# A change to a kernel

A Trainium2 kernel in raw Bass. Each change is traced through the code before it is run; then its result is given, and at the end why.

## The inputs

From the reference program:

~~~python
D_MODEL = 1024
BATCH = 1
SEQ = 4096
DEPTH = 1
D_MIX = D_MODEL
POOL_WIDTH = D_MIX // 2
RWKV_WIDTH = D_MIX - POOL_WIDTH
POOL_WINDOWS = (2, 4, 8, 16)
POOL_GROUPS = len(POOL_WINDOWS)
POOL_GROUP_DIM = POOL_WIDTH // POOL_GROUPS
RWKV_HEAD_DIM = 64
RWKV_HEADS = RWKV_WIDTH // RWKV_HEAD_DIM
DECAY_LORA = 64
ICLR_LORA = 64
GN_EPS = 64e-5
NORM_EPS = 1e-6
OFF_POOL_V = 0
OFF_POOL_G = OFF_POOL_V + POOL_WIDTH
OFF_R = OFF_POOL_G + POOL_WIDTH
OFF_K = OFF_R + RWKV_WIDTH
OFF_V = OFF_K + RWKV_WIDTH
OFF_WD = OFF_V + RWKV_WIDTH
OFF_AD = OFF_WD + DECAY_LORA
OFF_RG = OFF_AD + ICLR_LORA
D_IN_PROJ = OFF_RG + RWKV_WIDTH
SHIFT_COLS = OFF_RG - OFF_R
kernel_name = "hymba_pool_rwkv7_hybrid"
_drawn_inputs = setup_inputs
def setup_inputs(seed: int = 0) -> dict:
    key = jax.random.key(seed)
    ks = jax.random.split(key, 24)
    f = jnp.float32
    L = DEPTH
    nrm = lambda k, shp, sc: jax.random.normal(k, shp, f) * sc
    return {
        "x": jax.random.normal(ks[0], (BATCH, SEQ, D_MODEL), f),
        "c": jax.random.normal(ks[1], (BATCH, D_MODEL), f),
        "w_ada": nrm(ks[2], (L, D_MODEL, 3 * D_MODEL), D_MODEL ** -0.5),
        "b_ada": nrm(ks[3], (L, 3 * D_MODEL), 0.01),
        "norm_gain": 1.0 + nrm(ks[4], (L, D_MODEL), 0.05),
        "w_in": nrm(ks[5], (L, D_MODEL, D_IN_PROJ), D_MODEL ** -0.5),
        "pool_w": nrm(ks[6], (L, POOL_GROUPS, POOL_GROUP_DIM, POOL_GROUP_DIM), POOL_GROUP_DIM ** -0.5),
        "pool_scale": 1.0 + nrm(ks[7], (L, POOL_WIDTH), 0.1),
        "mu": jax.random.uniform(ks[8], (L, SHIFT_COLS), f),
        "w0": jax.random.uniform(ks[9], (L, RWKV_WIDTH), f, minval=-6.0, maxval=1.0),
        "w_lora_up": nrm(ks[10], (L, DECAY_LORA, RWKV_WIDTH), 0.1 * DECAY_LORA ** -0.5),
        "a0": nrm(ks[11], (L, RWKV_WIDTH), 0.1),
        "a_lora_up": nrm(ks[12], (L, ICLR_LORA, RWKV_WIDTH), 0.1 * ICLR_LORA ** -0.5),
        "k_k": 0.85 + nrm(ks[13], (L, RWKV_WIDTH), 0.05),
        "k_a": 1.0 + nrm(ks[14], (L, RWKV_WIDTH), 0.05),
        "r_k": nrm(ks[15], (L, RWKV_HEADS, RWKV_HEAD_DIM), 0.1),
        "lnx_w": 1.0 + nrm(ks[16], (L, RWKV_WIDTH), 0.05),
        "lnx_b": nrm(ks[17], (L, RWKV_WIDTH), 0.01),
        "w_out": nrm(ks[18], (L, D_MIX, D_MODEL), D_MIX ** -0.5),
        "final_gain": 1.0 + nrm(ks[19], (D_MODEL,), 0.05),
    }
def setup_inputs(seed=0):
    import zlib
    import numpy as np
    out = dict(_drawn_inputs(seed))
    spreads = {}
    factors = {'b_ada': 4.5, 'w_lora_up': 8.0, 'a0': 3.273, 'lnx_w': 3.616, 'lnx_b': 27.007}
    for name, (base, spread) in spreads.items():
        noise = np.random.default_rng([zlib.crc32(name.encode()), seed]).standard_normal(out[name].shape)
        drawn = base * np.exp(spread * noise) if base else spread * noise
        out[name] = __import__('jax').numpy.asarray(drawn.astype(out[name].dtype))
    for name, factor in factors.items():
        out[name] = (out[name] * factor).astype(out[name].dtype)
    return out
~~~

## The kernel

This version passes the check below. Parts that the changes do not touch are left out, as marked.

~~~python
from contextlib import ExitStack
import math
import concourse.bass as bass
from concourse import mybir
F32 = mybir.dt.float32
BF16 = mybir.dt.bfloat16
ALU = mybir.AluOpType
ACT = mybir.ActivationFunctionType
AX = mybir.AxisListType
P = 128
D = 1024
KT = D // P
SEQ = 4096
POOLW = 512
PT = POOLW // P
RW = 512
NP = RW // P
HD = 64
LORA = 64
WIN = (2, 4, 8, 16)
HALO = 15
# ... lines 22 to 24 left out
DECAY = math.exp(-0.5)
T1 = 512
N1 = SEQ // T1
J1 = T1 // P
TH = T1 // 2
KH = KT // 2
T2 = 128
N2 = SEQ // T2
C = 64
NC = T2 // C
MIX = 13
# ... lines 36 to 50 left out
    def __init__(self, sem, per, start=0):
        self.sem, self.per, self.start = sem, per, start
    def at(self, n, k):
        return n * self.per + (self.start + k)
class Steps:
    def __init__(self, eng, own):
        self.eng, self.own = eng, own
    def block(self, n):
        self.n, self.count = n, {}
    def __call__(self, ins, signal=None, hold=True):
        s = signal or self.own
        self.count[s] = self.count.get(s, 0) + 1
        ins.then_inc(s.sem, 1)
        if hold:
            self.eng.wait_ge(s.sem, s.at(self.n, self.count[s]))
    def wait(self, signal, k, back=0):
        self.eng.wait_ge(signal.sem, signal.at(self.n, k - back * signal.per))
# ... lines 68 to 71 left out
def rows_of(view, n):
    if isinstance(n, int):
        return view[n]
    part = view[bass.ds(n, 1)]
    return part.rearrange("a p d -> (a p) d") if len(part.shape) == 3 else part.rearrange("a p j d -> (a p) j d")
def let_through(eng, gate):
    eng.sem_inc(gate, 1)
def loop(eng, start, end, step=1):
    return eng.bass.Fori(start, end, step, engines=bass.OrderedEngineSet([eng.engine]), hint_back_edge=True)
def wide(v):
    return v.unsqueeze(2).broadcast_to([P, NP, T2])
def chunks(t):
    return t.rearrange("p a (c t) -> p a c t", t=C)
def half(e):
    return slice(HD * e, HD * e + HD)
def build(nc, A, out):
    h1 = nc.dram_tensor("h1_dram", (SEQ, D), F32, kind="Internal").ap()
    xt = nc.dram_tensor("xt_dram", (N2, P, KT, T2), F32, kind="Internal").ap()
    ctx = ExitStack()
    with ctx:
        def sb(name, shape, dt=F32, stack=ctx):
            return stack.enter_context(nc.sbuf_tensor(name, shape, dt))
        def sem(name, stack=ctx):
            return stack.enter_context(nc.semaphore(name))
        banks = [ctx.enter_context(nc.psum_tensor(f"banks{b}", [P, n, 512], F32)) for b, n in ((0, 2), (2, 2), (4, 1), (5, 2), (7, 1))]
        bank = [t[:, i] for t, n in zip(banks, (2, 2, 1, 2, 1)) for i in range(n)]
# ... lines 98 to 110 left out
        ones = sb("ones", [P, HD])
# ... lines 112 to 119 left out
        omu = sb("omu", [P, MIX])
        negv = sb("negv", [P, 2, NP])
        oka = sb("oka", [P, NP])
        eps = sb("eps", [P, 3])
# ... lines 124 to 130 stand in the diff
        def w2_tile(k, t):
            group, q = w2_group(t)
            return group[:, k, q * P:(q + 1) * P]
        w2_in = [sem(f"w2_in{t0}") for t0, _, _ in W2]
# ... lines 135 to 139 left out
        mm_ps1, sum_ready1, diff_ready1, h_ready1, yc_ready1 = (Signal(sem(n), k) for n, k in (
# ... lines 141 to 143 left out
        def first_pass():
# ... lines 145 to 147 left out
            raw_u_in = [sem(f"raw_u_in{k}", st) for k in range(0, KT, 2)]
# ... lines 149 to 162 left out
            part = [fgain[:, i * TH:(i + 1) * TH] for i in range(3)]
            inv_cnt = rows[:, 0:PT * 16].rearrange("p (g t) -> p g t", g=PT)
            stat = rows[:, PT * 16:PT * 16 + 3 * J1].rearrange("p (a j) -> p a j", a=3)
            xT = sb("xT", [P, KT, T1], stack=tiles)
# ... lines 167 to 182 left out
            xT_ps = Signal(sem("xT_ps", st), KT)
            xT_ready = Signal(sem("xT_ready", st), KT)
# ... lines 185 to 339 left out
                def project(n, first=False, late=None):
                    for g in range(PT):
                        project_pair(n, g, first, late)
# ... lines 343 to 618 left out
            def vector(dve, meanwhile):
# ... lines 620 to 664 left out
                link(nc.vector.tensor_scalar(omu[:, :], v("mu", 0, MIX), -1.0, 1.0, ALU.mult, ALU.add))
                link(nc.vector.tensor_scalar(negv[:, 0, :], v("w0", 0, NP), -1.0, None, ALU.mult))
                link(nc.vector.tensor_scalar(negv[:, 1, :], v("a0", 0, NP), -1.0, None, ALU.mult))
                link(nc.vector.tensor_scalar(oka[:, :], v("k_a", 0, NP), -1.0, 1.0, ALU.mult, ALU.add))
# ... lines 669 to 715 left out
                def differences(n, g, first=False):
# ... lines 717 to 728 left out
                    nc.vector.scalar_tensor_tensor(out=gc[:, g, lo:], in0=w[:, HALO + lo:], scalar=1.0 / WIN[g], in1=u[:, g, HALO + lo:],
                                                   op0=ALU.mult, op1=ALU.subtract).then_inc(diff_ready.sem, 1)
                def mixed(n, first=False):
# ... lines 732 to 734 left out
                    if not first:
                        s.wait(out_ps, 2 * J1, back=1)
                    for b in range(2):
                        of = slice(2 * b, 2 * b + 2)
                        nc.vector.tensor_tensor(yc[:, of, :], gc[:, of, :], gate[:, of, :], ALU.mult).then_inc(yc_ready.sem, 1)
                def residual(n, i):
# ... lines 741 to 746 left out
                    nc.vector.tensor_tensor(xr[:, j, o], bank[BANK_OUT[h]][:, :], xr[:, j, o], ALU.add).then_inc(h_ready.sem, 1)
# ... lines 748 to 808 left out
        def second_pass():
            st = ctx
            def new(name, shape, dt=F32):
                return sb(name, shape, dt, stack=st)
# ... lines 813 to 832 stand in the diff
            LA = [new(f"LA{e}", [P, NP, NC, 2, C]) for e in range(2)]
            SV = [new(f"SV{e}", [P, NP, HD]) for e in range(2)]
            AI = new("AI", [P, 2, NC, 2, 2, HD])
            WL = new("WL", [P, 2, NC, 2, HD])
            bonus = [new("bonus0", [P, NP, T2])]
# ... lines 838 to 843 left out
            LX = new("LX", [P, 2, NC, 2, 2, HD])
# ... lines 845 to 850 left out
            xT_loaded = [sem(f"xT_loaded{j}", st) for j in range(2)]
            h_loaded, stored = sem("h_loaded", st), sem("stored", st)
            wo2_ready, zero_ready, zero_link, set_link = (
                sem("wo2_ready", st), sem("zero_ready", st), sem("zero_link", st), sem("set_link", st))
# ... lines 855 to 858 left out
            pool_own = signal("pool2_own", NC)
            act_own = signal("act2_own", 1)
# ... lines 861 to 871 stand in the diff
            lora_ps = signal("lora_ps", 2)
            e_ready = signal("e_ready", 2 * NP)
            clamp_ready = signal("clamp_ready", 2)
# ... lines 875 to 882 stand in the diff
            rn_ready = signal("rn_ready", 1)
            rk_ready = signal("rk_ready", 1)
            bonus_ps = signal("bonus_ps", 1)
            lhs_ready = signal("lhs_ready", 1)
# ... lines 887 to 896 left out
            bk_ready = signal("bk_ready", 1)
# ... lines 898 to 926 left out
            out_ready = signal("out_ready", 1)
# ... lines 928 to 936 stand in the diff
            def each_block(eng, run):
# ... lines 938 to 944 left out
            def sync(sp):
                def load_xT(n, par, first=False):
# ... lines 947 to 953 stand in the diff
                    sp.dma_start(rows_of(out_t, n), hr[:, :]).then_inc(stored, 16)
                    sp.wait_ge(stored, n * 16 + 16)
                def run(n, first, ahead, par):
# ... lines 957 to 961 left out
                    sp.dma_start(hr[:, :], rows_of(h1_t, n)).then_inc(h_loaded, 16)
# ... lines 963 to 970 left out
            def tensor(pe):
                s = Steps(pe, None)
                nx = Steps(pe, None)
                pv = Steps(pe, None)
                def by_halves(o, lhsT, rhs, start=True, stop=True):
# ... lines 976 to 1006 stand in the diff
                                last.then_inc(lora_ps.sem, 1)
                def key_norm():
                    nx.wait(kk2_ready, 1)
                    by_halves(bank[4], head_sum, rn[:, :, :].rearrange(flat)).then_inc(norm_ps.sem, 1)
                def bonus_sum():
                    s.wait(rk_ready, 1)
                    s.wait(mix_ready, 4)
# ... lines 1014 to 1016 left out
                def variance():
                    pv.wait(ysq_ready, 1)
                    by_halves(bank[6], head_mean, rs[:, :, :].rearrange(flat)).then_inc(var_ps.sem, 1)
# ... lines 1020 to 1025 left out
                def inverses(fill, other, first):
# ... lines 1027 to 1043 left out
                    if first:
                        pe.wait_ge(zero_ready, 2)
# ... lines 1046 to 1076 left out
                def state_and_output(j, first=False):
# ... lines 1078 to 1091 left out
                    for p in range(NP):
                        for e in range(2):
                            o = bank[6][half(e), p * HD:(p + 1) * HD]
# ... lines 1095 to 1101 stand in the diff
                    if first:
                        pe.wait_ge(wo2_ready, 1)
                    else:
                        variance()
                    bonus_sum()
                    if first:
                        pe.wait_ge(h_ready1.sem, h_ready1.at(N1 - 1, 2 * J1))
                    else:
                        pv.wait(sum_ready, 1)
                    let_through(pe, pe_gate)
# ... lines 1112 to 1118 stand in the diff
                    s.wait(bk_ready, 1)
                    s.wait(rg_ready, 1)
                    if not first:
                        pv.wait(rs_ready, 1)
                    let_through(pe, pe_gate)
                    for j in range(NC):
                        for p in range(NP):
                            for e in range(2):
                                o = j * 256 + p * HD
                                last = nc.tensor.transpose(bank[(6, 0)[e]][:, o:o + HD], BK[half(e), p, j].rearrange(flat),
                                                           ident[half(e), half(e)])
                    last.then_inc(bt_ps.sem, 1)
                    s.wait(lhs_ready, 1)
                    for j in range(NC):
                        if j:
                            s.wait(v_ready, NC)
                        for p in range(NP):
                            for e in range(2):
                                last = nc.tensor.matmul(bank[((2, 3), (4, 7))[j][e]][:, p * P:(p + 1) * P], BK[half(e), p, j].rearrange(flat),
# ... lines 1138 to 1144 stand in the diff
                    nx.block(n + 1)
# ... lines 1146 to 1160 stand in the diff
                    fill(2, halves=True)
                    if ahead:
                        key_norm()
                    from_state(1)
                    fill(1, halves=True)
# ... lines 1166 to 1193 stand in the diff
                    out_half(1)
                return prologue, blocks
            def scalar(act):
                s = Steps(act, act_own)
# ... lines 1198 to 1217 stand in the diff
                        hd(nc.scalar.activation(sig[:, i, p], bank[2 + i][:, p * P:(p + 1) * P], ACT.Exp, scale=-1.0,
                                                bias=negv[:, i, p:p + 1]), e_ready, hold=False)
# ... lines 1220 to 1223 left out
                def key_square():
                    hd.wait(kk_ready, 1)
                    hd(nc.scalar.activation(rn[:, :, :], kk[:, :, :], ACT.Square), kk2_ready, hold=False)
                def key_scale():
                    hd.wait(norm_ps, 1)
                    hd(nc.scalar.activation(rn[:, :, :].rearrange(flat), bank[4][:, :], ACT.Ln, bias=eps[:, 1:2]))
                    hd(nc.scalar.activation(rn[:, :, :], rn[:, :, :], ACT.Exp, scale=-0.5), rn_ready)
# ... lines 1231 to 1239 stand in the diff
                    pv(nc.scalar.activation(rs[:, :, :], rs[:, :, :], ACT.Exp, scale=-0.5), rs_ready)
# ... lines 1241 to 1247 left out
                def take_step(i):
                    for a in range(2):
                        if i < LV:
                            s.wait(wt_ready, piece(i + 1, a))
                            to, of = LX[:, a].rearrange("p j q x t -> p j (q x t)"), step_banks[a][:, :, 0:256]
                        elif i < STEPS - 1:
                            s.wait(w_ready, piece(i + 1, a))
                            to, of = (x[:, :, :, 1] for x in (LX[:, a], step_banks[a][:, :, :].rearrange("p j (q x t) -> p j q x t", q=4, x=2)))
                            of = of[:, :, 0:2]
                        else:
                            s.wait(step_ps, piece(i, a))
                            to, of = LX[:, a, :, :, 0], step_banks[a][:, :, 0:P].rearrange("p j (q t) -> p j q t", q=2)
# ... lines 1260 to 1272 left out
                def run(n, first, ahead, par):
# ... lines 1274 to 1279 left out
                    for j in range(NC):
                        s(nc.scalar.activation(Vt[:, j].rearrange(flat), bank[(5, 7)[j]][:, 0:256], ACT.Copy), v_ready, hold=bool(j))
                    for b in range(2):
# ... lines 1283 to 1303 stand in the diff
                    s(nc.scalar.activation(rgate[:, :, :], rgate[:, :, :], ACT.Exp, scale=-1.0), gsig_ready)
                    take_step(4)
                    take_step(5)
# ... lines 1307 to 1313 stand in the diff
                    if ahead:
# ... lines 1315 to 1324 left out
                        key_scale()
# ... lines 1326 to 1344 stand in the diff
                sigmoid(0)
# ... lines 1346 to 1352 left out
            def gpsimd(pool):
# ... lines 1354 to 1356 left out
                def copy(to, of, one):
                    return nc.gpsimd.tensor_tensor(to, of, one, ALU.mult)
                def ones_of(part):
                    return ones[part, :].unsqueeze(1).broadcast_to([HD, NP, HD])
                def head(n):
                    hd.block(n)
                    hd.wait(k2_ready, 1)
                    hd.wait(exps_ready, 1)
                    for e in range(2):
                        h = half(e)
                        hd(nc.gpsimd.tensor_tensor(BK[h, :, :, 1 - e], chunks(k2[h]), chunks(egi[h]), ALU.mult),
                           kt_ready if e else head_pool)
# ... lines 1369 to 1376 stand in the diff
                    for j in range(NC):
# ... lines 1378 to 1390 left out
                pool.wait_ge(diff_ready1.sem, diff_ready1.at(N1 - 1, PT))
                pool.wait_ge(mm_ps1.sem, mm_ps1.at(N1 - 1, 7 * PT))
                pool.wait_ge(xT_stored, 16 * J1 * N1)
                pool.wait_ge(yc_ready1.sem, yc_ready1.at(N1 - 1, 2))
                for t in [*LA, *SV]:
# ... lines 1396 to 1402 stand in the diff
                for to in (AI[:, :, :, :, 1, :].rearrange("p a j q t -> p (a j) q t"), WL[:, :, :, :, :].rearrange("p a j q t -> p (a j) q t")):
                    k += 1
                    one = [P, 2 * NC, 2, HD]
                    copy(to, ident64[:, :].unsqueeze(1).unsqueeze(1).broadcast_to(one), ones[:, :].unsqueeze(1).unsqueeze(1).broadcast_to(one))\
                        .then_inc(zero_link, 1)
                    pool.wait_ge(zero_link, k)
                pool.sem_inc(zero_ready, 1)
                each_block(pool, run)
            def vector(dve):
                s = Steps(dve, dve_own)
                hd = Steps(dve, head_dve)
# ... lines 1414 to 1429 stand in the diff
                    hd.wait(eth_ready, 1)
# ... lines 1431 to 1438 stand in the diff
                def decay_sum():
# ... lines 1440 to 1463 stand in the diff
                        pv(nc.vector.scalar_tensor_tensor(out=Y[:, p], in0=Y[:, p], scalar=v("lnx_w", p), in1=rs[:, p],
                                                          op0=ALU.mult, op1=ALU.mult), hold=(p == NP - 1))
# ... lines 1466 to 1487 left out
                def state_sum(j):
                    s.wait(s_ps, j + 1)
                    for e in range(2):
                        h = half(e)
                        s(nc.vector.tensor_tensor(stmp[h], per_head(bank[7][h, 0:256]), SV[e][h], ALU.add),
                          sum_ready if e and j else None, hold=bool(e) or j > 0)
# ... lines 1494 to 1509 left out
                def turn(a):
                    s(nc.vector.transpose(W[:, a].rearrange("p j q t -> p (j q t)"), WT[:, a].rearrange("p j q t -> p (j q t)")),
                      w_ready, hold=False)
# ... lines 1513 to 1524 left out
                def run(n, first, ahead, par):
                    s.block(n)
                    hd.block(n + 1)
                    if not first:
                        pv.block(n - 1)
                        pv.wait(y_ps, NC)
# ... lines 1531 to 1549 stand in the diff
                            s.wait(gram_ps, 2 * j + e + 1)
# ... lines 1551 to 1553 left out
                        for e in range(2):
                            h = half(e)
                            s(nc.vector.tensor_tensor(AI[h, :, j, :, 0], SM[j][e][h, :, 0].rearrange("q (a p) t -> q a p t", a=2),
                                                      ident64[h, :].unsqueeze(1).unsqueeze(1).broadcast_to([HD, 2, 2, HD]), ALU.add),
                              hold=bool(e and j))
# ... lines 1559 to 1563 left out
                    factor(0)
# ... lines 1565 to 1571 stand in the diff
                    factor(2)
                    s.wait(erg_ready, 1)
                    s(nc.vector.tensor_scalar(rgate[:, :, :], rgate[:, :, :], LN_MAX, None, ALU.min), gclamp_ready)
                    factor(3)
# ... lines 1576 to 1582 stand in the diff
                    s.wait(gsig_ready, 1)
                    s(nc.vector.tensor_tensor(rgate[:, :, :], rgate[:, :, :], rg[:, :, :], ALU.mult), rgate_ready)
                    take_r(0)
# ... lines 1586 to 1593 stand in the diff
                        clamp(1)
                    s.wait(y_ps, 1)
                    new_state(0, s, s_ready)
                    if ahead:
# ... lines 1598 to 1609 stand in the diff
                between = []
# ... lines 1611 to 1633 stand in the diff
                    first_residual(N1 - 1, 3)
# ... lines 1635 to 1650 left out
        first, second = first_pass(), second_pass()
        with nc.Block() as block:
            @block.sync
            def _(sp):
# ... lines 1655 to 1658 left out
            def _(pe):
                prologue, blocks = second[1](pe)
# ... lines 1661 to 1663 left out
            def _(act):
# ... lines 1665 to 1692 left out
~~~

## The check

Each version is built for the chip and then run in the instruction-level simulator with its race detector on. The run must end, and the outputs must be finite and agree with the reference within bounds. A version can fail by a data race, a semaphore race, a deadlock, NaN or inf, wrong values, a read of memory that it has not written, or a refusal by the build. The simulator fills memory that was never written with NaN and refuses most reads of bytes that still belong to an earlier tile.

## Change 1, to the kernel above

~~~diff
--- before.py
+++ after.py
@@ -124,7 +124,7 @@
         def v(name, t=0, n=1):
             return vec[:, ROWS[name][0] + t:ROWS[name][0] + t + n]
         junk = sb("junk", [P, D], BF16)
-        W2 = ((0, 4, 0), (4, 4, 4096), (8, 4, 8192), (13, 4, 12288), (12, 1, 16384))
+        W2 = ((8, 4, 0), (4, 4, 4096), (0, 4, 8192), (13, 4, 12288), (12, 1, 16384))
         def w2_group(t):
             t0, n, at = next(g for g in W2 if g[0] <= t < g[0] + g[1])
             return wts[:, at:at + KT * n * P].rearrange("p (k c) -> p k c", k=KT), t - t0
@@ -813,20 +813,20 @@
             def signal(name, per, start=0):
                 return Signal(sem(name, st), per, start)
             hr = gate_row
-            xT = [new(f"xT2{j}", [P, KT, T2]) for j in range(2)]
-            mix = new("mix", [P, MIX, T2])
-            prev = new("prev", [P, MIX, 1 + T2])
+            xT = new("xT2", [P, KT, 2, T2])
+            mix = new("mix", [P, MIX, 2, T2])
+            prev = new("prev", [P, 2, 2, 2, 1 + T2])
+            carry = new("carry", [P, MIX])
             rg = new("rg", [P, NP, T2])
             th = new("th", [P, T2])
             sig = new("sig", [P, 2, NP, T2])
             G = new("G", [P, NP, T2])
-            egx = new("egx", [P, NP, T2])
+            decay = new("decay", [P, NP, NC, 1 + C])
             egi = new("egi", [P, NP, T2])
             kk = new("kk", [P, NP, T2])
             rn = new("rn", [P, NP, T2])
-            t2 = new("t2", [P, NP, T2])
             k2 = new("k2", [P, NP, T2])
-            rk = new("rk", [P, NP, T2])
+            rk = sig[:, 0]
             BK = new("BK", [P, NP, NC, 2, C])
             dend = new("dend", [P, NP, NC])
             hstat = new("hstat", [P, 3])
@@ -861,11 +861,12 @@
             act_half = signal("act_half", NC)
             tail_act = signal("tail_act", 1)
             tail_dve = signal("tail_dve", 2 * NP + 1)
-            group_ps = signal("group_ps", 5)
+            group_ps = signal("group_ps", 5, 5)
             rg_ready = signal("rg_ready", 1)
-            mix_in = signal("mix_in", MIX)
-            mix_ready = signal("mix_ready", 4)
-            carry_ready = signal("carry_ready", 1)
+            mix_in = signal("mix_in", 4, 4)
+            mix_ready = signal("mix_ready", 4, 4)
+            taken = signal("taken", 4, 4)
+            carried = signal("carried", 4, 4)
             eth_ready = signal("eth_ready", 1)
             k2_ready = signal("k2_ready", 1)
             th_ready = signal("th_ready", 1)
@@ -875,8 +876,7 @@
             ln_own = signal("ln_own", 2)
             sig_ready = signal("sig_ready", 2)
             G_ready = signal("G_ready", 1)
-            gprev_ready = signal("gprev_ready", 1)
-            exps_ready = signal("exps_ready", 3)
+            exps_ready = signal("exps_ready", 2)
             kk_ready = signal("kk_ready", 1)
             kk2_ready = signal("kk2_ready", 1)
             norm_ps = signal("norm_ps", 1)
@@ -928,9 +928,14 @@
             QUARTERS = ((0, 0), (1, 1), (0, 1), (1, 0))
             def piece(i, a):
                 return 2 * i + a + 1
-            GROUPS = [(12, 1, 0), (0, 4, 1), (4, 4, 0), (8, 4, 1), (13, 4, 0)]
-            MIXED = [1, 5, 9, 13]
-            SLOTS = [(gr, q, k) for gr, (_, n, _) in enumerate(GROUPS) for q in range(n) for k in (0, KT // 2)]
+            GROUPS = ([(0, 2, 0), (2, 2, 1), (10, 1, 0), (11, 1, 1), (13, 4, 0)],
+                      [(12, 1, 0), (4, 2, 1), (6, 2, 0), (8, 2, 1), (13, 4, 0)])
+            GATE = 4
+            SLOTS = [[(gr, q, k) for gr, (_, w, _) in enumerate(g) for q in range(w) for k in range(0, KT, KT // 2 if gr == GATE else KT // 4)]
+                     for g in GROUPS]
+            def both(b, q, seg=None):
+                t = bank[b][:, q * 2 * T2:(q + 1) * 2 * T2].rearrange("p (s t) -> p s t", s=2)
+                return t if seg is None else t[:, seg]
             h1_t = h1.rearrange("(m p) d -> m p d", p=P)
             out_t = out[0].rearrange("(m p) d -> m p d", p=P)
             flat = "p a b -> p (a b)"
@@ -947,7 +952,7 @@
                     if not first:
                         sp.wait_ge(group_ps.sem, group_ps.at(n - 2, 5))
                         let_through(sp, sp_gate)
-                    sp.dma_start(xT[par][:, :, :], rows_of(xt, n)).then_inc(xT_loaded[par], 16)
+                    sp.dma_start(xT[:, :, par, :], rows_of(xt, n)).then_inc(xT_loaded[par], 16)
                 def store(n):
                     sp.wait_ge(out_ready.sem, out_ready.at(n, 1))
                     let_through(sp, sp_gate)
@@ -976,31 +981,51 @@
                     for c in range(2):
                         last = nc.tensor.matmul(o[half(c)], lhsT[:, half(c)], rhs, start=start, stop=stop)
                     return last
-                def project(m, n, par, prologue=False, halves=False):
-                    gr, q, k0 = SLOTS[m]
-                    t0, w, b = GROUPS[gr]
+                def project(m, n, par, prologue=False, halves=False, seg=None):
+                    gr, q, k0 = SLOTS[par][m]
+                    t0, w, b = GROUPS[par][gr]
                     if q == 0 and k0 == 0:
                         if gr == 0:
-                            pe.wait_ge(xT_loaded[par], (n - par) * 8 + 16)
-                            if not prologue:
+                            if prologue:
+                                for j in range(2 if seg is None else 1):
+                                    pe.wait_ge(xT_loaded[j], 16)
+                                if seg is None:
+                                    nx.wait(mix_ready, 3, back=1)
+                            else:
+                                pe.wait_ge(xT_loaded[par], (n - par) * 8 + 16)
+                                if seg is None:
+                                    pe.wait_ge(xT_loaded[1 - par], (n + 1 - (1 - par)) * 8 + 16)
                                 s.wait(bt_ready, 2)
                         elif gr > 1:
                             nx.wait(mix_ready, gr - 1)
-                        elif not prologue:
+                        elif prologue:
+                            if seg is None:
+                                nx.wait(mix_ready, 4, back=1)
+                        else:
                             s.wait(prep_ready, 1)
                         if prologue:
-                            pe.wait_ge(w2_in[[g[0] for g in W2].index(t0)], 32 if t0 == 12 else 16)
-                    for k in range(k0, k0 + KT // 2):
-                        last = (by_halves if halves else nc.tensor.matmul)(
-                            bank[b][:, q * P:(q + 1) * P], w2_tile(k, t0 + q), xT[par][:, k, :],
-                            start=(k == 0), stop=(k == KT - 1))
-                    if q == w - 1 and k0:
+                            pe.wait_ge(*w2_landed(t0))
+                    one = nc.tensor.matmul if not halves else by_halves
+                    for k in range(k0, k0 + (KT // 2 if gr == GATE else KT // 4)):
+                        if gr == GATE:
+                            to, x = bank[b][:, q * P:(q + 1) * P], xT[:, k, par]
+                        elif seg is None:
+                            to, x = bank[b][:, q * 2 * T2:(q + 1) * 2 * T2], xT[:, k].rearrange("p s t -> p (s t)")
+                        else:
+                            to, x = both(b, q, seg), xT[:, k, seg]
+                        last = one(to, w2_tile(k, t0 + q), x, start=(k == 0), stop=(k == KT - 1))
+                    if q == w - 1 and last_slot(par, m):
                         last.then_inc(group_ps.sem, 1)
-                def low_rank():
+                def last_slot(par, m):
+                    return m + 1 == len(SLOTS[par]) or SLOTS[par][m + 1][0] != SLOTS[par][m][0]
+                def w2_landed(t):
+                    i = next(i for i, g in enumerate(W2) if g[0] <= t < g[0] + g[1])
+                    return w2_in[i], 32 if W2[i][0] == 12 else 16
+                def low_rank(pb):
                     nx.wait(mix_ready, 1)
                     nx.wait(th_ready, 1)
                     for p in range(NP):
-                        for i, (part, rhs) in enumerate(((slice(0, LORA), th[0:LORA, :]), (slice(LORA, P), mix[LORA:P, 12, :]))):
+                        for i, (part, rhs) in enumerate(((slice(0, LORA), th[0:LORA, :]), (slice(LORA, P), mix[LORA:P, 12, pb]))):
                             last = nc.tensor.matmul(bank[2 + i][:, p * P:(p + 1) * P], up[part, p * P:(p + 1) * P], rhs,
                                                     start=True, stop=True)
                             if p == NP - 1:
@@ -1095,7 +1120,7 @@
                             nc.tensor.matmul(o, UV[j][e][:, p], SM[j][e][:, p, 1], start=True, stop=False)
                             last = nc.tensor.matmul(o, SV[e][:, p], LA[e][:, p, j, 1], start=False, stop=True)
                     last.then_inc(y_ps.sem, 1)
-                def front(n, first=False):
+                def front(n, first=False, par=0):
                     s.block(n)
                     if not first:
                         pv.block(n - 1)
@@ -1112,7 +1137,7 @@
                     for p in range(NP):
                         for r, c in QUARTERS:
                             j = int(r == c)
-                            last = nc.tensor.matmul(bank[(5, 7)[j]][half(c), p * HD:(p + 1) * HD], mix[half(r), 8 + p, j * C:(j + 1) * C],
+                            last = nc.tensor.matmul(bank[(5, 7)[j]][half(c), p * HD:(p + 1) * HD], mix[half(r), 8 + p, par, j * C:(j + 1) * C],
                                                     center[half(r), half(r)], start=True, stop=True)
                     last.then_inc(vt_ps.sem, 1)
                     s.wait(kt_ready, 1)
@@ -1138,7 +1163,7 @@
                                                         LA[e][half(e), p, j].rearrange(flat), start=True, stop=True)
                                 if p == NP - 1:
                                     last.then_inc(gram_ps.sem, 1)
-                def back(n, first=False, ahead=True, par=0):
+                def back(n, first=False, ahead=2, par=0):
                     s.block(n)
                     if not first:
                         pv.block(n - 1)
@@ -1146,15 +1171,15 @@
                     m = [0]
                     def fill(k=1, halves=False):
                         for _ in range(k):
-                            if ahead and m[0] < len(SLOTS):
-                                project(m[0], n + 1, 1 - par, halves=halves)
+                            if ahead and m[0] < len(SLOTS[1 - par]):
+                                project(m[0], n + 1, 1 - par, halves=halves, seg=1 if ahead == 1 else None)
                                 m[0] += 1
                     fill(6)
                     s.wait(bt_ready, 2)
                     inverses(fill, (lambda h: None) if first else out_half, first)
                     from_state(0, first)
                     if ahead:
-                        low_rank()
+                        low_rank(1 - par)
                     solve(0)
                     fill(2, halves=True)
                     state_and_output(0, first)
@@ -1166,28 +1191,33 @@
                     solve(1)
                     fill(2, halves=True)
                     state_and_output(1)
-                    fill(len(SLOTS), halves=True)
+                    fill(len(SLOTS[1 - par]), halves=True)
                 def prologue():
+                    nx.block(-1)
+                    pe.wait_ge(sum_ready1.sem, sum_ready1.at(N1 - 1, 7 * PT))
+                    for m in range(len(SLOTS[1])):
+                        if SLOTS[1][m][0] != GATE:
+                            project(m, -1, 1, prologue=True, seg=0)
+                    pe.sem_inc(group_ps.sem, 1)
                     nx.block(0)
-                    pe.wait_ge(sum_ready1.sem, sum_ready1.at(N1 - 1, 7 * PT))
-                    for m in range(len(SLOTS)):
+                    for m in range(len(SLOTS[0])):
                         project(m, 0, 0, prologue=True)
-                    low_rank()
+                    low_rank(0)
                     key_norm()
                 def blocks():
                     front(0, True)
                     back(0, True)
-                    front(1)
+                    front(1, par=1)
                     back(1, par=1)
                     front(2)
                     for n in range(2, N2 - 3, 2):
                         back(n)
-                        front(n + 1)
+                        front(n + 1, par=1)
                         back(n + 1, par=1)
                         front(n + 2)
-                    back(N2 - 2)
-                    front(N2 - 1)
-                    back(N2 - 1, ahead=False, par=1)
+                    back(N2 - 2, ahead=1)
+                    front(N2 - 1, par=1)
+                    back(N2 - 1, ahead=0, par=1)
                     pv.block(N2 - 1)
                     variance()
                     out_half(0)
@@ -1198,20 +1228,34 @@
                 hd = Steps(act, head_act)
                 nx = Steps(act, None)
                 pv = Steps(act, tail_act)
-                def take_group(n, gr):
+                def take_group(n, par, gr, seg=None):
                     nx.block(n)
-                    t0, w, b = GROUPS[gr]
+                    t0, w, b = GROUPS[par][gr]
                     nx.wait(group_ps, gr + 1)
-                    if gr == 4:
+                    if gr == GATE:
                         nx(nc.scalar.activation(rg[:, :, :].rearrange(flat), bank[b][:, :], ACT.Copy), rg_ready, hold=False)
                         return
+                    before, col = prev[:, b], carry[:, t0:t0 + w]
+                    f = par if seg is None else seg
+                    nx.count[taken] = nx.count[carried] = nx.count[mix_in] = gr
+                    if not (isinstance(n, int) and n < 1):
+                        nx.wait(carried, gr + 1, back=2)
+                    else:
+                        act.wait_ge(zero_ready, 1)
+                    nc.scalar.activation(before[:, 0:w, f, 0:1], col.unsqueeze(2), ACT.Copy)
                     for q in range(w):
-                        src = bank[b][:, q * P:(q + 1) * P]
-                        t = t0 + q
-                        nx(nc.scalar.activation(prev[:, t, 1:], src, ACT.Copy, scale=v("mu", t)), mix_in, hold=False)
-                def exp_tanh():
+                        to, of = (before[:, q, :, 1:], both(b, q)) if seg is None else (before[:, q, seg, 1:], both(b, q, seg))
+                        ins = nc.scalar.activation(to, of, ACT.Copy, scale=v("mu", t0 + q))
+                    nx(ins, taken)
+                    if seg is None:
+                        nx(nc.scalar.activation(before[:, 0:w, 1 - f, 0:1], before[:, 0:w, f, T2:T2 + 1], ACT.Copy), mix_in, hold=False)
+                        f = 1 - f
+                    else:
+                        act.sem_inc(mix_in.sem, 1)
+                    nx(nc.scalar.activation(col.unsqueeze(2), before[:, 0:w, f, T2:T2 + 1], ACT.Copy), carried, hold=False)
+                def exp_tanh(pb):
                     hd.wait(mix_ready, 1)
-                    hd(nc.scalar.activation(th[0:LORA, :], mix[0:LORA, 12, :], ACT.Exp, scale=-2.0), eth_ready)
+                    hd(nc.scalar.activation(th[0:LORA, :], mix[0:LORA, 12, pb], ACT.Exp, scale=-2.0), eth_ready)
                 def exp_low_rank(i):
                     hd.wait(lora_ps, i + 1)
                     for p in range(NP):
@@ -1231,9 +1275,7 @@
                 def decays():
                     hd.wait(G_ready, 1)
                     hd(nc.scalar.activation(egi[:, :, :], G[:, :, :], ACT.Exp, scale=DECAY), exps_ready)
-                    hd.wait(gprev_ready, 1)
-                    hd(nc.scalar.activation(sig[:, 0], G[:, :, :], ACT.Exp, scale=-DECAY), exps_ready)
-                    hd(nc.scalar.activation(egx[:, :, :], egx[:, :, :], ACT.Exp, scale=-DECAY), exps_ready)
+                    hd(nc.scalar.activation(decay[:, :, :, 1:], chunks(G), ACT.Exp, scale=-DECAY), exps_ready)
                 def group_scale():
                     pv.wait(var_ps, 1)
                     pv(nc.scalar.activation(rs[:, :, :].rearrange(flat), bank[6][:, :], ACT.Ln, bias=eps[:, 2:3]))
@@ -1283,21 +1325,21 @@
                         s.wait(bt_ps, 1)
                         s(nc.scalar.activation(BT[b][:, :, :, :].rearrange("p j a b -> p (j a b)"), bank[(6, 0)[b]][:, :], ACT.Copy), bt_ready)
                     if ahead:
-                        s.wait(carry_ready, 1)
-                        take_group(n + 1, 0)
+                        seg = 1 if ahead == 1 else None
+                        take_group(n + 1, 1 - par, 0, seg)
                     if first:
                         act.wait_ge(h_stored, 16 * J1 * N1)
                     take_step(0)
                     second_values(UV[1])
                     if ahead:
-                        exp_tanh()
+                        exp_tanh(1 - par)
                     take_step(1)
                     if not first:
                         pv.wait(y2_ready, 1)
                     s(nc.scalar.activation(rgate[:, :, :], rg[:, :, :], ACT.Exp, scale=-1.0), erg_ready)
                     take_step(2)
                     if ahead:
-                        take_group(n + 1, 1)
+                        take_group(n + 1, 1 - par, 1, seg)
                     take_step(3)
                     s.wait(gclamp_ready, 1)
                     s(nc.scalar.activation(rgate[:, :, :], rgate[:, :, :], ACT.Ln, bias=1.0), gln_own)
@@ -1307,7 +1349,7 @@
                     if not first:
                         residual_norm(n - 1)
                     if ahead:
-                        take_group(n + 1, 2)
+                        take_group(n + 1, 1 - par, 2, seg)
                     if ahead:
                         exp_low_rank(0)
                     take_u(0)
@@ -1326,19 +1368,21 @@
                     take_u(1)
                     if ahead:
                         decays()
-                        take_group(n + 1, 3)
+                        take_group(n + 1, 1 - par, 3, seg)
                     take_y(1)
                     s(nc.scalar.activation(rs[:, :, :], Y[:, :, :], ACT.Square), ysq_ready)
                     if ahead:
                         s.wait(rgate_ready, 1)
-                        take_group(n + 1, 4)
+                        take_group(n + 1, 1 - par, GATE)
                         hd.end("act head")
                     s.end("act")
                 hd.block(0)
-                take_group(0, 0)
-                exp_tanh()
-                for gr in range(1, 5):
-                    take_group(0, gr)
+                take_group(-1, 1, 0, 0)
+                exp_tanh(0)
+                for gr in range(1, GATE):
+                    take_group(-1, 1, gr, 0)
+                for gr in range(GATE + 1):
+                    take_group(0, 0, gr)
                 exp_low_rank(0)
                 exp_low_rank(1)
                 key_square()
@@ -1369,8 +1413,6 @@
                     hd.end("pool head")
                 def run(n, first, ahead, par):
                     s.block(n)
-                    s.wait(mix_ready, 4)
-                    s(copy(prev[:, :, 0:1], prev[:, :, T2:T2 + 1], ones[:, 0:MIX].unsqueeze(2)), carry_ready)
                     if not first:
                         pv.block(n - 1)
                         pv.wait(y2_ready, 1)
@@ -1396,7 +1438,10 @@
                     k += 1
                     nc.gpsimd.memset(t[:], 0.0).then_inc(zero_link, 1)
                     pool.wait_ge(zero_link, k)
-                nc.gpsimd.memset(prev[:, :, 0:1], 0.0).then_inc(zero_ready, 1)
+                nc.gpsimd.memset(decay[:, :, :, 0:1], 1.0).then_inc(zero_link, 1)
+                k += 1
+                pool.wait_ge(zero_link, k)
+                nc.gpsimd.memset(carry[:, :], 0.0).then_inc(zero_ready, 1)
                 pool.wait_ge(zero_ready, 1)
                 head(0)
                 pool.wait_ge(h_ready1.sem, h_ready1.at(N1 - 1, 2 * J1))
@@ -1414,16 +1459,16 @@
                 nx = Steps(dve, None)
                 pv = Steps(dve, tail_dve)
                 fn = Steps(dve, None)
-                def shift(n, i):
+                def shift(n, par, i, seg=None):
                     nx.block(n)
-                    t0, w, _ = GROUPS[i]
+                    t0, w, b = GROUPS[par][i]
                     nx.count[mix_ready] = i
-                    nx.wait(mix_in, MIXED[i])
-                    b = GROUPS[i][2]
+                    nx.wait(mix_in, i + 1)
                     for q in range(w):
                         t = t0 + q
-                        ins = nc.vector.scalar_tensor_tensor(out=mix[:, t], in0=bank[b][:, q * P:(q + 1) * P], scalar=omu[:, t:t + 1],
-                                                             in1=prev[:, t, 0:T2], op0=ALU.mult, op1=ALU.add)
+                        of = slice(0, 2) if seg is None else seg
+                        ins = nc.vector.scalar_tensor_tensor(out=mix[:, t, of], in0=both(b, q)[:, of], scalar=omu[:, t:t + 1],
+                                                             in1=prev[:, b, q, of, 0:T2], op0=ALU.mult, op1=ALU.add)
                         if q == w - 1:
                             nx(ins, mix_ready)
                 def tanh():
@@ -1431,8 +1476,8 @@
                     hd(nc.vector.tensor_scalar_add(th[0:LORA, :], th[0:LORA, :], 1.0))
                     hd(nc.vector.reciprocal(th[0:LORA, :], th[0:LORA, :]))
                     hd(nc.vector.tensor_scalar(th[0:LORA, :], th[0:LORA, :], 2.0, -1.0, ALU.mult, ALU.add), th_ready)
-                def key():
-                    hd(nc.vector.tensor_tensor(kk[:, :, :], mix[:, 4:8, :], wide(v("k_k", 0, NP)), ALU.mult), kk_ready)
+                def key(pb):
+                    hd(nc.vector.tensor_tensor(kk[:, :, :], mix[:, 4:8, pb], wide(v("k_k", 0, NP)), ALU.mult), kk_ready)
                 def clamp(i):
                     hd.wait(e_ready, NP * (i + 1))
                     hd(nc.vector.tensor_scalar(sig[:, i], sig[:, i], LN_MAX, None, ALU.min), clamp_ready)
@@ -1440,24 +1485,22 @@
                     hd.wait(sig_ready, 1)
                     hd(nc.vector.tensor_tensor_scan(G[:, :, :].rearrange(flat), restart[:, :], sig[:, 0].rearrange(flat), 0.0,
                                                     ALU.mult, ALU.add), G_ready)
-                def decay_ahead():
-                    hd(nc.vector.tensor_tensor(egx[:, :, :], G[:, :, :], sig[:, 0], ALU.subtract), gprev_ready, hold=False)
-                def new_key():
+                def new_key(pb):
                     hd.wait(sig_ready, 2)
                     for p in range(NP):
-                        hd(nc.vector.tensor_scalar(t2[:, p], sig[:, 1, p], v("k_a", p), oka[:, p:p + 1], ALU.mult, ALU.add), hold=(p == NP - 1))
-                    hd(nc.vector.tensor_tensor(k2[:, :, :], mix[:, 4:8, :], t2[:, :, :], ALU.mult), k2_ready)
-                    hd(nc.vector.tensor_tensor(rk[:, :, :], mix[:, 0:4, :], k2[:, :, :], ALU.mult), rk_ready)
+                        hd(nc.vector.tensor_scalar(k2[:, p], sig[:, 1, p], v("k_a", p), oka[:, p:p + 1], ALU.mult, ALU.add), hold=(p == NP - 1))
+                    hd(nc.vector.tensor_tensor(k2[:, :, :], mix[:, 4:8, pb], k2[:, :, :], ALU.mult), k2_ready)
+                    hd(nc.vector.tensor_tensor(rk, mix[:, 0:4, pb], k2[:, :, :], ALU.mult), rk_ready)
                 def taken_key():
                     hd.wait(rn_ready, 1)
                     hd(nc.vector.tensor_tensor(kk[:, :, :], kk[:, :, :], rn[:, :, :], ALU.mult))
-                    hd(nc.vector.scalar_tensor_tensor(out=t2[:, :, :], in0=kk[:, :, :], scalar=-1.0, in1=sig[:, 1],
+                    hd(nc.vector.scalar_tensor_tensor(out=rn[:, :, :], in0=kk[:, :, :], scalar=-1.0, in1=sig[:, 1],
                                                       op0=ALU.mult, op1=ALU.mult))
                 def decayed_key():
                     hd.wait(exps_ready, 1)
                     for e in range(2):
                         h = half(e)
-                        hd(nc.vector.tensor_tensor(BK[h, :, :, e], chunks(t2[h]), chunks(egi[h]), ALU.mult), bk_ready if e else None, hold=False)
+                        hd(nc.vector.tensor_tensor(BK[h, :, :, e], chunks(rn[h]), chunks(egi[h]), ALU.mult), bk_ready if e else None, hold=False)
                 def group_scale(par):
                     pv.wait(rs_ready, 1)
                     for p in range(NP):
@@ -1531,19 +1574,18 @@
                     s.wait(exps_ready, 2)
                     for e in range(2):
                         h = half(e)
-                        s(nc.vector.tensor_tensor(LA[e][h, :, :, 1], chunks(mix[h, 0:4]), chunks(sig[h, 0]), ALU.mult), hold=False)
+                        s(nc.vector.tensor_tensor(LA[e][h, :, :, 1], chunks(mix[h, 0:4, par]), decay[h, :, :, 1:], ALU.mult), hold=False)
                     if first:
                         between[0]()
-                    s.wait(exps_ready, 3)
                     for e in range(2):
                         h = half(e)
-                        s(nc.vector.tensor_tensor(LA[e][h, :, :, 0], chunks(kk[h]), chunks(egx[h]), ALU.mult), lhs_ready if e else None,
+                        s(nc.vector.tensor_tensor(LA[e][h, :, :, 0], chunks(kk[h]), decay[h, :, :, 0:C], ALU.mult), lhs_ready if e else None,
                           hold=False)
                     if not first:
                         new_state(NC - 1, pv, carried_ready)
-                    s(nc.vector.tensor_copy(dend[:, :, :].unsqueeze(3), chunks(sig[:, 0])[:, :, :, C - 1:C]), hold=False)
+                    s(nc.vector.tensor_copy(dend[:, :, :].unsqueeze(3), decay[:, :, :, C:C + 1]), hold=False)
                     s.wait(bonus_ps, 1)
-                    s(nc.vector.tensor_tensor(bonus[par][:, :, :].rearrange(flat), bank[1][:, :], mix[:, 8:12, :].rearrange(flat), ALU.mult),
+                    s(nc.vector.tensor_tensor(bonus[par][:, :, :], bank[1].rearrange("p (a b) -> p a b", b=T2), mix[:, 8:12, par], ALU.mult),
                       prep_ready)
                     for j in range(NC):
                         for e in range(2):
@@ -1565,7 +1607,7 @@
                     if not first:
                         group_gate()
                     if ahead:
-                        shift(n + 1, 0)
+                        shift(n + 1, 1 - par, 0, 1 if ahead == 1 else None)
                     factor(1)
                     if ahead:
                         tanh()
@@ -1576,7 +1618,7 @@
                     if not first:
                         residual(n - 1, 0)
                     if ahead:
-                        shift(n + 1, 1)
+                        shift(n + 1, 1 - par, 1, 1 if ahead == 1 else None)
                     last_factor()
                     if not first:
                         residual(n - 1, 1)
@@ -1586,8 +1628,8 @@
                     if not first:
                         final_norm(n - 1)
                     if ahead:
-                        shift(n + 1, 2)
-                        key()
+                        shift(n + 1, 1 - par, 2, 1 if ahead == 1 else None)
+                        key(1 - par)
                         clamp(0)
                     state_sum(0)
                     if ahead:
@@ -1598,12 +1640,11 @@
                         decay_sum()
                     take_r(1)
                     if ahead:
-                        decay_ahead()
-                        new_key()
+                        new_key(1 - par)
                     state_sum(1)
                     if ahead:
                         taken_key()
-                        shift(n + 1, 3)
+                        shift(n + 1, 1 - par, 3, 1 if ahead == 1 else None)
                         decayed_key()
                         hd.end("dve head")
                     s.end("dve")
@@ -1611,23 +1652,24 @@
                 def prologue(first_residual):
                     hd.block(0)
                     dve.wait_ge(zero_ready, 1)
-                    shift(0, 0)
+                    shift(-1, 1, 0, 0)
                     tanh()
-                    shift(0, 1)
+                    shift(-1, 1, 1, 0)
                     dve.wait_ge(w2_in[4], 32)
                     for t in range(NP):
                         nc.vector.tensor_tensor(wo2[:, t, :], wo2[:, t, :], gate_row[:, :], ALU.mult).then_inc(set_link, 1)
                     dve.wait_ge(set_link, NP)
                     dve.sem_inc(wo2_ready, 1)
-                    shift(0, 2)
-                    key()
-                    shift(0, 3)
+                    shift(-1, 1, 2, 0)
+                    key(0)
+                    shift(-1, 1, 3, 0)
+                    for i in range(GATE):
+                        shift(0, 0, i)
                     clamp(0)
                     clamp(1)
                     decay_sum()
-                    decay_ahead()
                     first_residual(N1 - 1, 0)
-                    new_key()
+                    new_key(0)
                     first_residual(N1 - 1, 1)
                     taken_key()
                     first_residual(N1 - 1, 2)
~~~

### Trace

1. The diff in order.
- `W2`: reorders weight groups inside `wts`. Tiles 8-11 go at 0 and tiles 0-3 at 8192.
- Buffers: `xT`, `mix` gain a two-block axis; `prev` becomes [P, 2 banks, 2 tiles, 2 blocks, 129]; `carry` and `decay` are new; `egx` and `t2` go; `rk` becomes `sig[:, 0]`.
- Signals: `group_ps` gets start 5; `mix_in`, `mix_ready`, `taken`, `carried` get per 4, start 4; `gprev_ready` and `carry_ready` go; `exps_ready` is 2 per block.
- `GROUPS`/`SLOTS`: one table per parity, banks 0 and 1.
- Sync: load target `xT[:, :, par, :]`.
- PE: `project` over 256 columns, `low_rank(pb)`, `front`/`back` with `par` and `ahead` in {2, 1, 0}, a prologue with an extra pass n = -1.
- ACT: `take_group` with carry columns, `exp_tanh(pb)`, `decays`, a prologue with n = -1 and n = 0.
- Pool: the carry copy goes; memsets of `decay` and `carry` are added.
- DVE: `shift`, `key`, `new_key`, `taken_key`, `LA` factors, `bonus`, and the prologue.

2. Weights. Each four-tile group fills KT*4*P = 4096 columns, so 0, 4096, 8192 and 12288 stay disjoint. `w2_tile` and `w2_landed` both search by tile range. Tile 10 resolves to the group starting at 8, index 0; tile 12 to index 4 with 32. DVE's `w2_in[4]` still names tile 12. The loader takes its order from left-out lines. No inconsistency is printed.

3. Do the two-block columns meet the right blocks? For odd n, tiles 12 and 4-9 are projected for n (slot 1) and n+1 (slot 0). For even n, tiles 0-3, 10 and 11 are projected for n (slot 0) and n+1 (slot 1). Pass -1 with `seg=0` supplies tiles 12 and 4-9 of block 0. At n = 31, `seg=1` leaves the absent block out. `carry` is zero first, and afterwards holds the last column of the later block. The dataflow closes.

4. Are matmul shapes and PSUM legal? Two tiles of 256 fp32 columns give 512, one bank. Each tile finishes its k loop before the next one's `start`, so the bits cleared bank-wide harm no open sum. The Trainium skill page "PSUM — Partial Sum Buffer" gives that clearing rule. Closed.

5. `xT` waits: n = 1 needs slot 1 at 16 and slot 0 at (2-0)*8+16 = 32; n = 2 needs 32 in both. Each matches one 16 per load. The overwrite for block n waits for `group_ps.at(n - 2, 5)`, the last reader of that slot. The order of loads and stores in sync's `run` is left out.

6. New start values. `at(n, k)` is `n * per + start + k`.
- `mix_ready.at(-1, k)` = -4+4+k = k, so pass -1 raises it to 1, 2, 3, 4.
- `mix_ready.at(0, 1)` = 0+4+1 = 5, first reached by `shift(0, 0, 0)`.
- `group_ps.at(-1, k)` = k and `group_ps.at(0, 1)` = 6.
- `mix_in.at(-1, 1)` = 1 and `mix_in.at(0, 1)` = 5.

Each caller's block number, with any `back`, is therefore to be checked against the pass it depends on.

7. ACT prologue by hand. It sets `hd.block(0)`, then calls `take_group(-1, 1, 0, 0)`.
- `nx.block(-1)`; `nx.wait(group_ps, 1)` waits for 1, met by PE's first group.
- `act.wait_ge(zero_ready, 1)` is met by Pool's memset of `carry`.
- The carry copy and the tile copy follow. `nx(ins, taken)` waits for `taken` 1, which its own instruction meets.
- `act.sem_inc(mix_in.sem, 1)` makes `mix_in` 1, and `carried` becomes 1.

Next is `exp_tanh(0)`. Its first line is `hd.wait(mix_ready, 1)`. `take_group` changed only `nx.n`, so `hd.n` is still 0. The wait is for `mix_ready` >= 5, not >= 1.

8. Can `mix_ready` reach 5 while ACT waits there? Its printed increments are those of `shift` through `nx(ins, mix_ready)`.
- Pass -1 can give at most 4.
- The fifth needs `shift(0, 0, 0)`, whose `nx.wait(mix_in, i + 1)` asks for `mix_in` >= 5.
- `mix_in` is raised only in `take_group`, on ACT. The fifth increment comes from `take_group(0, 0, 0)`, which stands after `exp_tanh(0)` and after three more pass -1 groups in ACT's program.

ACT thus waits on an increment that depends on its own later instructions.

9. Where do the others stop? DVE: `shift(-1, 1, 0, 0)` waits for `mix_in` 1, runs, and sets `mix_ready` to 1. `tanh()` then has `hd.wait(eth_ready, 1)`, and `eth_ready` comes from the activation behind ACT's blocked wait. DVE never reaches `shift(-1, 1, 1, 0)`. PE: group 2 of pass -1 waits for `mix_ready` 1 and goes. Group 3 waits for `mix_ready.at(-1, 2)` = 2 and stays. Pool's `head(0)` waits for `k2_ready` and stays. The cycle is closed among ACT, DVE and PE.

10. Could left-out lines release it? `Signal.at`, `Steps.block`, `Steps.wait`, `hd.block(0)` and the body of `exp_tanh` are all printed. `hd = Steps(act, head_act)` and `nx = Steps(act, None)` are separate objects. Before the change, `mix_ready` had start 0, and `at(0, 1)` was 1, met by `shift(0, 0)`. The new start with an unchanged head block number breaks exactly this wait. The steady state is sound: `hd` at n+1 asks for group 0 of n+1, which precedes it on ACT.

11. PE adds `pe.sem_inc(group_ps.sem, 1)` straight after group 3's matmul, with no wait between. The PSUM page says a sequencer-side increment can fire while a matmul is in flight. `group_ps` could then read 4 before group 3 lands, while `take_group(-1, 1, 3, 0)` waits for 4. This is a possible semaphore race, but by step 9 PE stops before group 3's first matmul and never reaches that increment.

12. Other places, briefly.
- `rk = sig[:, 0]`: `decay_sum` reads `sig[:, 0]` and holds before `new_key` overwrites it; the old exp into `sig[:, 0]` now goes to `decay`.
- `decay[..., 0]` is set to 1.0 by Pool before `zero_ready`, and column C is the chunk end, so `decay[..., 0:C]` replaces `egx`.
- `taken_key` reads `rn` in its first, held instruction, then overwrites it. Order closed.
- ACT and DVE choose `seg` from `ahead == 1`; the values `each_block` passes are left out.
- Even parity has 8 slots in group 0 against `fill(6)`; whether `inverses` fills two more before it needs ACT is left out.

13. Ranking. The wait in `exp_tanh(0)` for `mix_ready` 5 is certain on every schedule and is met in the prologue, before the increment of step 11 and before any block runs. The forecast is a hang: ACT in `exp_tanh(0)`, DVE in `tanh()`, PE before group 3 of pass -1.

Verdict before the run: it deadlocks (chance of passing: 3 in 100).

### Result

The version deadlocked.

~~~text
DeadlockException: Deadlock detected!
simulate(): machine quiescent with 9 timeline(s) still parked — deadlock:
  Core 0: DVE waits for ACT, ACT waits for DVE.
  The program has branches, so an instruction said to be still to come may never run.
  Core 0: DVE is stuck at I-18872 (TensorScalarPtr, kernel.py:1476): eth_ready (Sem195) is 0 and must be >= 1. ACT I-16565 (Activation, kernel.py:1258) would add 1, but ACT is stuck at it; 5 more instructions would add to it.
  Core 0: ACT is stuck at I-16565 (Activation, kernel.py:1258): mix_ready (Sem192) is 1 and must be >= 5. DVE I-18880 (TensorScalarPtr, kernel.py:1470) would add 1, but comes 5 instructions after I-18872, where DVE is stuck; 26 more instructions would add to it.
  Core 0: PL is stuck at I-17900 (EventSemaphore, just before kernel.py:1411): k2_ready (Sem196) is 0 and must be >= 1. DVE I-18931 (TensorTensor, kernel.py:1492) would add 1, but comes 40 instructions after I-18872, where DVE is stuck; 5 more instructions would add to it.
  Core 0: SP is stuck at I-312 (EventSemaphore, just before kernel.py:228): h_ready (Sem111) is 56 and must be >= 58. DVE I-18924 (TensorTensor, kernel.py:747) would add 1, but comes 35 instructions after I-18872, where DVE is stuck; 7 more instructions would add to it.
  Core 0: PE is stuck at I-1505 (EventSemaphore, just before kernel.py:1016
~~~

## Trying a fix

Steps 7 to 9 found it: ACT's `mix_ready` >= 5 at I-16565 and DVE's `eth_ready` >= 1 at I-18872 form that cycle. `exp_tanh(0)` must wait for pass -1, count 1. Step 11's uncovered `pe.sem_inc` needs a completion wait too.

~~~diff
--- before.py
+++ after.py
@@ -1199,4 +1199,5 @@
                         if SLOTS[1][m][0] != GATE:
                             project(m, -1, 1, prologue=True, seg=0)
+                    pe.wait_ge(group_ps.sem, group_ps.at(-1, GATE))
                     pe.sem_inc(group_ps.sem, 1)
                     nx.block(0)
@@ -1254,6 +1255,6 @@
                         act.sem_inc(mix_in.sem, 1)
                     nx(nc.scalar.activation(col.unsqueeze(2), before[:, 0:w, f, T2:T2 + 1], ACT.Copy), carried, hold=False)
-                def exp_tanh(pb):
-                    hd.wait(mix_ready, 1)
+                def exp_tanh(pb, back=0):
+                    hd.wait(mix_ready, 1, back)
                     hd(nc.scalar.activation(th[0:LORA, :], mix[0:LORA, 12, pb], ACT.Exp, scale=-2.0), eth_ready)
                 def exp_low_rank(i):
@@ -1379,5 +1380,5 @@
                 hd.block(0)
                 take_group(-1, 1, 0, 0)
-                exp_tanh(0)
+                exp_tanh(0, back=1)
                 for gr in range(1, GATE):
                     take_group(-1, 1, gr, 0)
~~~

With `back=1`, block 0 waits for 4 + 1 - 4 = 1, which the first shift supplies, while `hd` keeps its counts. PE waits for `group_ps` 4 before adding the fifth. The unchanged order of SP's loads, the values of `ahead`, and six fills against eight slots in an even pass rest on left-out lines and could hide another deadlock. The printed dependencies otherwise favour passing. Chance of passing: 62 in 100.

The patched version passed the check.

The pass confirms that the count of 1 ends the hang; the patched version was not run on a chip. No run left out the first hunk, the `pe.wait_ge`, with the other two in place, so the need for it rests on the code. Together they cure: `back=1` delays nothing, while `pe.wait_ge` gives up issuing pass 0's first matmuls while group 3 is in flight. For even blocks `low_rank`, and after block 0 `exp_tanh` too, still wait a pass longer than tile 12 needs, which closes no cycle.

## Why change 1 failed

The deciding rule comes from the code and the message: a wait must not need an increment that lies behind it. Before the change `mix_ready` started at 0 and block 0 was the first pass, so the same line asked for the first shift. Both engines' in-order programs hold the same waits on a chip, so it would hang too (not run).

The trace in hindsight. The forecast of a hang was right, for the right cause; steps 6 to 8 decided it. One false statement, in step 9: "The cycle is closed among ACT, DVE and PE". The cycle has two members, ACT and DVE, as the message's first `Core 0` line says; by the code, PE only waits on `mix_ready` 2 behind it. The second fault, in step 11, was never reached by the failing run, and the patched version orders that increment behind group 3. Steps 2, 5 and 12 left points to left-out lines; the patched version's pass shows no fault there in the simulator.

To carry over. When an extra pass is put before block 0 and a signal's start is raised to match, recompute each wait on that signal in the prologue, above all those made through another step counter that still says block 0, and check that the count can be reached without the waiting engine's own later instructions, directly or through another engine.
